# A change to a kernel

A Trainium2 kernel in raw Bass. Each change is traced through the code before it is run; then its result is given, and at the end why.

## The inputs

From the reference program:

~~~python
D_MODEL = 1024
BATCH = 1
SEQ = 1024
DEPTH = 1
DEC_BATCH = 1
DEC_SEQ = 64
PAST_LEN = 128
CHUNK = 64
EPS = 1e-6
A_HEADS = 8
A_HEAD_DIM = 64
A_WIDTH = A_HEADS * A_HEAD_DIM
BAND_CHUNKS = 8
BAND_PAST = BAND_CHUNKS * CHUNK
BAND_LEN = BAND_PAST + CHUNK
REL_CLIP = 128
MASK_VALUE = -1e30
R_HEADS = 4
R_KEY_DIM = 128
R_VAL_DIM = 128
R_QK_WIDTH = R_HEADS * R_KEY_DIM
R_V_WIDTH = R_HEADS * R_VAL_DIM
ROPE_BASE = 10000.0
P_HEADS = 8
P_KEYS = 128
P_EXPERTS = P_KEYS * P_KEYS
P_QUERY_DIM = 256
P_HALF = P_QUERY_DIM // 2
P_TOPK = 16
P_TOKEN_BLOCK = 128
IN_SIZES = (A_WIDTH, A_WIDTH, A_WIDTH, R_QK_WIDTH, R_QK_WIDTH, R_V_WIDTH, R_V_WIDTH, D_MODEL, D_MODEL)
IN_WIDTH = sum(IN_SIZES)
kernel_name = "streaming_band_attn_retention_peer"
_drawn_inputs = setup_inputs
def setup_inputs(seed: int = 0) -> dict:
    key = jax.random.key(seed)
    ks = jax.random.split(key, 20)
    f32 = jnp.float32
    def nrm(k, shape, scale):
        return jax.random.normal(k, shape, f32) * scale
    rows = min(BAND_PAST, PAST_LEN)
    return {
        "x_prompt": nrm(ks[0], (BATCH, SEQ, D_MODEL), 1.0),
        "x_sample": nrm(ks[1], (DEC_BATCH, DEC_SEQ, D_MODEL), 1.0),
        "cache_attn_k": nrm(ks[2], (DEPTH, DEC_BATCH, rows, A_HEADS, A_HEAD_DIM), 1.0),
        "cache_attn_v": nrm(ks[3], (DEPTH, DEC_BATCH, rows, A_HEADS, A_HEAD_DIM), 1.0),
        "state_retention": nrm(ks[4], (DEPTH, DEC_BATCH, R_HEADS, R_KEY_DIM, R_VAL_DIM), 0.5),
        "mix_norm_g": 1.0 + nrm(ks[5], (DEPTH, D_MODEL), 0.02),
        "w_in": nrm(ks[6], (DEPTH, D_MODEL, IN_WIDTH), D_MODEL ** -0.5),
        "attn_q_norm_g": 1.0 + nrm(ks[7], (DEPTH, A_HEAD_DIM), 0.02),
        "attn_k_norm_g": 1.0 + nrm(ks[8], (DEPTH, A_HEAD_DIM), 0.02),
        "attn_rel_bias": nrm(ks[9], (DEPTH, A_HEADS, 2 * REL_CLIP + 1), 0.1),
        "ret_out_norm_g": 1.0 + nrm(ks[10], (DEPTH, R_HEADS, R_VAL_DIM), 0.02),
        "w_branch_attn": nrm(ks[11], (DEPTH, A_WIDTH, D_MODEL), A_WIDTH ** -0.5),
        "w_branch_ret": nrm(ks[12], (DEPTH, R_V_WIDTH, D_MODEL), R_V_WIDTH ** -0.5),
        "w_out": nrm(ks[13], (DEPTH, D_MODEL, D_MODEL), D_MODEL ** -0.5),
        "ffn_norm_g": 1.0 + nrm(ks[14], (DEPTH, D_MODEL), 0.02),
        "peer_w_query": nrm(ks[15], (DEPTH, D_MODEL, P_HEADS * P_QUERY_DIM), D_MODEL ** -0.5),
        "peer_sub_keys": nrm(ks[16], (DEPTH, P_HEADS, 2, P_KEYS, P_HALF), P_HALF ** -0.5),
        "peer_expert_u": nrm(ks[17], (DEPTH, P_EXPERTS, D_MODEL), D_MODEL ** -0.5),
        "peer_expert_v": nrm(ks[18], (DEPTH, P_EXPERTS, D_MODEL), P_HEADS ** -0.5),
    }
def setup_inputs(seed=0):
    import zlib
    import numpy as np
    out = dict(_drawn_inputs(seed))
    spreads = {}
    factors = {'attn_q_norm_g': 8.0,
     'attn_k_norm_g': 2.981,
     'attn_rel_bias': 3.928,
     'ret_out_norm_g': 3.522,
     'cache_attn_k': 8.0,
     'cache_attn_v': 8.0,
     'ffn_norm_g': 3.274}
    for name, (base, spread) in spreads.items():
        noise = np.random.default_rng([zlib.crc32(name.encode()), seed]).standard_normal(out[name].shape)
        drawn = base * np.exp(spread * noise) if base else spread * noise
        out[name] = jnp.asarray(drawn.astype(out[name].dtype))
    for name, factor in factors.items():
        out[name] = (out[name] * factor).astype(out[name].dtype)
    return out
~~~

## The kernel

This version passes the check below. Parts that the changes do not touch are left out, as marked.

~~~python
import math
from contextlib import ExitStack
import numpy as np
import concourse.bass as bass
from concourse import mybir
F32 = mybir.dt.float32
BF16 = mybir.dt.bfloat16
F32R = mybir.dt.float32r
U32 = mybir.dt.uint32
ALU = mybir.AluOpType
ACT = mybir.ActivationFunctionType
AX = mybir.AxisListType
P = 128
# ... lines 14 to 16 left out
NP = SEQ // P
NT = NP + 1
TOK = SEQ + DEC
TPAD = NT * P
# ... lines 21 to 24 left out
BT = BAND // P
# ... lines 26 to 31 left out
KSCALE = float(RD) ** -0.5
PH, PK, TOPK = 8, 128, 16
HC = 2 * PH
SLOTS = PH * TOPK
LOWEST = -3.0e38
CHUNK = 64
NS = 3
N0 = NS * P
HS = 64
# ... lines 41 to 43 left out
def at(start, size):
    return slice(start, start + size) if isinstance(start, int) else bass.ds(start, size)
def after(eng, sem, value):
    if not isinstance(value, int) or value > 0:
        eng.wait_ge(sem, value)
# ... lines 49 to 69 left out
def project(nc, d):
    NB = ZW // 512
    GR = 3
    GN = NT // GR
    with Stage(nc, "prj") as s:
# ... lines 75 to 78 left out
        ms = s.sb("ms", [P, NT])
        rs = s.sb("rs", [P, NT])
# ... lines 81 to 85 left out
        zo = s.sb("zo", [P, NT, 512])
        sq = zo[:, NT - 2:NT, :].rearrange("p a b -> p (a b)")
# ... lines 88 to 101 left out
        def _(sp):
# ... lines 103 to 117 left out
            with sp.Fori(1, NB) as b:
# ... lines 119 to 127 left out
        def _(act):
# ... lines 129 to 140 left out
            def high_w(b, slot, chunks=range(CH)):
                for c in chunks:
                    act.wait_ge(w_in[c % 2], 32 * b + 16 * (c // 2) + 16)
                    after(act, z_ready, NT * (b - 1))
                    nc.scalar.copy(w_hi[:, slot, 2 * c:2 * c + 2, :], w_raw[:, c % 2, :, :]).then_inc(w_hi_ready, 1)
            def out(b, tiles):
                for i in tiles:
                    act.wait_ge(z_ready, NT * b + i + 1)
                    after(act, z_stored[i // GN], 16 * b)
                    nc.scalar.copy(zo[:, i, :], zp[:, bank(i), :]).then_inc(z_out, 1)
                    if i % GN == GN - 1:
                        act.wait_ge(z_out, NT * b + i + 1)
                        act.dma_start(z_v[:, i - GN + 1:i + 1, at(b * 512, 512)],
                                      zo[:, i - GN + 1:i + 1, :]).then_inc(z_stored[i // GN], 16)
            def step(b, slot, last=False):
# ... lines 156 to 161 left out
                out(b, range(5, NT))
# ... lines 163 to 173 left out
            with act.Fori(0, NB // 2 - 1) as pair:
                step(2 * pair + 1, 1)
                step(2 * pair + 2, 0)
# ... lines 177 to 181 left out
        def _(dve):
            V = nc.vector
            def norm(g):
                dve.wait_ge(squared, GN * g + GN)
                V.tensor_scalar(ms[:, GN * g:GN * g + GN], ms[:, GN * g:GN * g + GN], 1.0 / D, EPS, ALU.mult, ALU.add
                                ).then_inc(mean_ready, 1)
                dve.wait_ge(rs_ready, g + 1)
                for u in range(GN):
                    i = GN * g + u
                    after(dve, turned, 2 * (i - GN) + 2)
                    V.scalar_tensor_tensor(out=h[:, u, :], in0=x[:, g % 2, u, :], scalar=rs[:, i:i + 1], in1=gain[:, :],
                                           op0=ALU.mult, op1=ALU.mult).then_inc(h_ready, 1)
# ... lines 194 to 213 left out
            with dve.Fori(1, NB // 2) as pair:
                low_w(2 * pair, 0)
                low_w(2 * pair + 1, 1)
            low_w(NB - 1, 0)
        @block.tensor
        def _(pe):
# ... lines 220 to 230 left out
            def multiply(b, slot, tiles=range(NT)):
                for i in tiles:
                    if isinstance(b, int) and b == 0:
                        pe.wait_ge(hT_lo_ready, 2 * i + 2)
                    before = i + 4 - NT if i < 4 else i - 4 if i < 8 else -1
                    after(pe, z_out, NT * b + before + 1)
                    for k in range(KD):
                        if i == 0 and k % 2 == 0:
                            pe.wait_ge(w_lo_ready, CH * b + k // 2 + 1)
                        for n, (p, q) in enumerate(passes):
# ... lines 241 to 250 left out
            with pe.Fori(0, NB // 2) as pair:
                multiply(2 * pair + 1, 1)
                multiply(2 * pair + 2, 0)
def gammas():
    return [1.0 - 2.0 ** (-5.0 - h) for h in range(RH)]
def mix(nc, d):
    with Stage(nc, "mix") as s:
# ... lines 258 to 297 left out
        S = s.pb("S", [P, 2, 1024])
# ... lines 299 to 306 left out
        names = """ident_in w_a_in w_r_in w_o_in bias_in bias_turned const_in cache_in za_in zqk_in zvg_in zg_in x_in state_in
# ... lines 308 to 317 left out
            k_stored v_stored x2_stored h2_stored h2_kept state_stored""".split()
# ... lines 319 to 331 left out
        def steps(eng, step):
            for i in range(BT):
                step(i, i)
            with eng.Fori(BT, NP - 1) as i:
# ... lines 336 to 340 left out
        def has(i):
            return not isinstance(i, int) or 0 <= i < NT
        def sample(i):
            return isinstance(i, int) and i == NP
        KEPT = NP - 1 - 2
        def keeps(i):
            return not isinstance(i, int) or i < KEPT
# ... lines 348 to 350 left out
        def _(sp):
# ... lines 352 to 377 left out
            def step(i, past):
                m = i - 1
                row = i * P if isinstance(i, int) else sp.snap((i + 1 - BT) * P)
# ... lines 381 to 389 left out
                if has(i + 1):
                    load_z(i + 1)
                    if not isinstance(i, int) or i + 1 >= BT:
                        if isinstance(i, int):
# ... lines 394 to 403 left out
                if isinstance(i, int) and i == 0:
# ... lines 405 to 407 left out
                if isinstance(i, int) and i == 0:
                    sp.wait_ge(bias_set, AH)
                    sp.dma_start(w_o[:, :, :], w_v[2]).then_inc(w_o_in, 16)
                if isinstance(i, int) and i == NP - 1:
                    sp.wait_ge(state_ready, RH * NP)
                    sp.dma_start(d["nsp"].rearrange("h d e -> d h e"), state[:, 0, :, :]).then_inc(state_stored, 16)
                if sample(i):
                    sp.wait_ge(state_ready, RH * NT)
# ... lines 416 to 418 left out
            with sp.Fori(BT, NP - 1) as i:
# ... lines 420 to 429 left out
            sp.wait_ge(x2_stored, 16 * NT)
# ... lines 431 to 435 left out
        def _(pool):
            nc.gpsimd.memset(half[:, :], -0.5).then_inc(halves_set, 1)
            pool.wait_ge(halves_set, 1)
            def prepare(m):
# ... lines 440 to 444 left out
                nc.gpsimd.tensor_tensor(sq[:, :], za[:, 0:2 * AW], za[:, 0:2 * AW], ALU.mult).then_inc(qk_squared, 1)
# ... lines 446 to 448 left out
            def rotary(m):
# ... lines 450 to 455 left out
                cos = cs[:, 0:1, :].broadcast_to([P, 2 * RH, RD // 2])
                sin = cs[:, 1:2, :].broadcast_to([P, 2 * RH, RD // 2])
                for n, (a, ta, b, tb, op, out) in enumerate(((x1, cos, x2_, sin, ALU.subtract, rot[:, :, 0:RD // 2]),
                                                             (x1, sin, x2_, cos, ALU.add, rot[:, :, RD // 2:RD]))):
                    nc.gpsimd.tensor_tensor(pa, a, ta, ALU.mult).then_inc(rot_part, 1)
                    nc.gpsimd.tensor_tensor(pb_, b, tb, ALU.mult).then_inc(rot_part, 1)
# ... lines 462 to 465 left out
            def step(i, past):
                if has(i):
                    pool.wait_ge(rotated, i + 1)
                    pool.wait_ge(rk_turned, i + 1)
                    kdec = k_dec[:, 1 if sample(i) else 0, :].rearrange("p (h o) -> p h o", o=1).broadcast_to([P, RH, RD])
                    nc.gpsimd.tensor_tensor(rot[:, RH:, :], rot[:, RH:, :], kdec, ALU.mult).then_inc(k_decayed, 1)
                if has(i + 1):
                    prepare(i + 1)
                if has(i):
# ... lines 475 to 479 left out
                    nc.gpsimd.tensor_tensor(sq[:, 0:RW], ro[:, :], ro[:, :], ALU.mult).then_inc(r_squared, 1)
# ... lines 481 to 495 left out
        def _(act):
            def prepare(m):
# ... lines 498 to 503 left out
                for odd in range(2):
                    rows = slice(64 * odd, 64 * odd + 64)
                    nc.scalar.copy(qpad[rows, odd:AH:2, :], four(X[rows, 1, :])).then_inc(q_padded, 1)
# ... lines 507 to 582 left out
            act.wait_ge(h2_stored, 16 * NT)
        @block.vector
        def _(dve):
            V = nc.vector
            def norms_mean(m):
                dve.wait_ge(qk_squared, m + 1)
                V.tensor_reduce(qk_ms[:, :], sq[:, :].rearrange("p (h e) -> p h e", e=AD), AX.X, ALU.add).then_inc(qk_summed, 1)
                dve.wait_ge(qk_summed, m + 1)
                V.tensor_scalar(qk_ms[:, :], qk_ms[:, :], 1.0 / AD, EPS, ALU.mult, ALU.add).then_inc(qk_mean, 1)
            def norms_scale(m):
# ... lines 593 to 596 left out
                if not isinstance(m, int) or m > BT:
                    dve.wait_ge(k_stored, 16 * (m - BT) + 16)
                V.tensor_tensor(qk[:, :].rearrange("p (h e) -> p h e", e=AD), za[:, 0:2 * AW].rearrange("p (h e) -> p h e", e=AD),
                                qk_rs[:, :].rearrange("p (h o) -> p h o", o=1).broadcast_to([P, 2 * AH, AD]), ALU.mult
# ... lines 601 to 603 left out
                gq = g_qk[:, :, :].rearrange("p c (o e) -> p c o e", o=1).broadcast_to([P, 2, AH, AD])
                V.tensor_tensor(qk4, qk4, gq, ALU.mult).then_inc(qk_ready, 1)
            def step(i, past):
                st = 1 if sample(i) else 0
                b0 = (BT - past) * P
                def softmax(h):
                    if has(i):
# ... lines 611 to 614 left out
                        V.tensor_tensor_reduce(out=sc[:, h % 2, 0:W], in0=S[:, h % 2, 0:W], in1=bias8[:, h, b0:b0 + W],
                                               scale=-float(AD) ** -0.5, scalar=-LOWEST, op0=ALU.add, op1=ALU.min,
                                               accum_out=neg_max[:, h:h + 1]).then_inc(softmax_in, 1)
                def gate(n):
                    if has(i - 1):
                        dve.wait_ge(gates_ready, i)
                        dve.wait_ge(branch_ready, 4 * (i - 1) + n + 1)
                        V.tensor_tensor(zg[:, n * 512:(n + 1) * 512], zg[:, n * 512:(n + 1) * 512], X[:, (2, 0, 1, 2)[n], :],
                                        ALU.mult).then_inc(gated, 1)
                softmax(0)
                softmax(1)
                if has(i - 2):
                    dve.wait_ge(f_rs_ready, i - 1)
                    V.scalar_tensor_tensor(out=sq[:, :], in0=x[:, :], scalar=f_rs[:, 0:1], in1=g_f[:, :],
                                           op0=ALU.mult, op1=ALU.mult).then_inc(h2_ready, 1)
                if has(i):
                    dve.wait_ge(rq_ready, i + 1)
                    V.tensor_tensor(rqdT[:, :, :], rqT[:, :, :], q_dec[:, :, :], ALU.mult).then_inc(rqd_ready, 1)
                    dve.wait_ge(inner_ready, i + 1)
                    V.tensor_tensor(inner[:, :, :], heads4(X[:, 0, :]), decay[:, :, :], ALU.mult).then_inc(inner_scaled, 1)
                    dve.wait_ge(r_gate_in, i + 1)
                    V.tensor_tensor(r_gate[:, :], r_gate[:, :], zvg[:, RW:2 * RW], ALU.mult).then_inc(r_silu, 1)
                softmax(2)
                if has(i):
                    dve.wait_ge(update_ready, i + 1)
                    for h in range(RH):
                        g_l = gammas()[h] ** (DEC if sample(i) else P)
                        V.scalar_tensor_tensor(out=state[:, st, h, :], in0=state[:, st, h, :], scalar=g_l,
                                               in1=X[:, 1, h * RD:(h + 1) * RD], op0=ALU.mult, op1=ALU.add).then_inc(state_ready, 1)
# ... lines 644 to 651 left out
                if has(i):
                    dve.wait_ge(r_squared, i + 1)
                    V.tensor_reduce(r_ms[:, :], heads4(sq[:, 0:RW]), AX.X, ALU.add).then_inc(r_summed, 1)
                    dve.wait_ge(r_summed, i + 1)
                    V.tensor_scalar(r_ms[:, :], r_ms[:, :], 1.0 / RD, EPS, ALU.mult, ALU.add).then_inc(r_mean, 1)
                softmax(6)
                gate(3)
                if has(i - 1):
                    dve.wait_ge(gated, 4 * i)
                    V.tensor_tensor(zg[:, 0:D], zg[:, 0:D], zg[:, D:2 * D], ALU.add).then_inc(merged, 1)
# ... lines 662 to 664 left out
                if has(i):
                    dve.wait_ge(r_rs_ready, i + 1)
                    dve.wait_ge(ret_out, i + 1)
                    V.tensor_tensor(heads4(ro[:, :]), heads4(ro[:, :]),
                                    r_rs[:, :].rearrange("p (h o) -> p h o", o=1).broadcast_to([P, RH, RD]), ALU.mult).then_inc(r_scaled, 1)
                    dve.wait_ge(r_scaled, i + 1)
                    V.tensor_tensor(ro[:, :], ro[:, :], g_r[:, :], ALU.mult).then_inc(r_gained, 1)
                    dve.wait_ge(r_gained, i + 1)
                    dve.wait_ge(r_silu, i + 1)
                    V.tensor_tensor(ro[:, :], ro[:, :], r_gate[:, :], ALU.mult).then_inc(r_ready, 1)
# ... lines 675 to 678 left out
                    V.tensor_tensor(oa[:, :].rearrange("p (h e) -> p h e", e=AD), M[:, :].rearrange("p (h e) -> p h e", e=AD),
                                    rden[:, :].rearrange("p (h o) -> p h o", o=1).broadcast_to([P, AH, AD]), ALU.mult
                                    ).then_inc(oa_ready, 1)
                if has(i - 1):
                    dve.wait_ge(x_in, 16 * i)
                    for n in range(2):
                        dve.wait_ge(proj_ready, 2 * (i - 1) + n + 1)
                        V.tensor_tensor(x[:, n * 512:(n + 1) * 512], x[:, n * 512:(n + 1) * 512], X[:, (2, 0)[n], :],
                                        ALU.add).then_inc(x2_ready, 1)
# ... lines 688 to 690 left out
                    V.tensor_tensor_reduce(out=sq[:, :], in0=x[:, :], in1=x[:, :], scale=1.0, scalar=0.0, op0=ALU.mult, op1=ALU.add,
                                           accum_out=f_ms[:, 0:1]).then_inc(f_squared, 1)
                    dve.wait_ge(f_squared, i)
                    V.tensor_scalar(f_ms[:, :], f_ms[:, :], 1.0 / D, EPS, ALU.mult, ALU.add).then_inc(f_mean, 1)
            norms_mean(0)
            for h in range(AH):
                dve.wait_ge(bias_turned, h + 1)
                V.tensor_scalar(bias8[:, h, :], S[:, h % 2, 0:BW], float(AD) ** 0.5, None, ALU.mult).then_inc(bias_set, 1)
# ... lines 699 to 709 left out
        def _(pe):
# ... lines 711 to 734 left out
            def step(i, past):
                st = 1 if sample(i) else 0
                first = 0 if isinstance(i, int) and i < BT or sample(i) else (i - BT) * P
                n_keys = past + 1
                def scores(h):
                    if has(i) and h < AH:
                        W = width(i, past)
                        after(pe, p_out, AH * i + h - 1)
                        last = mm(S[:, h % 2, 0:min(W, 512)], qpad[:, h, :], keysT[:, h // 2, at(first, min(W, 512))])
                        if W > 512:
                            last = mm(S[:, h % 2, 512:W], qpad[:, h, :], keysT[:, h // 2, at(first + 512, W - 512)])
# ... lines 746 to 753 left out
                def values(h):
                    if has(i):
# ... lines 756 to 759 left out
                        for k in range(n_keys):
                            w_ = DEC if sample(i) and k == 1 else P
                            vt = k if sample(i) or isinstance(i, int) and i < BT else i - BT + k
# ... lines 763 to 787 left out
                def branch(n):
                    if not has(i - 1):
                        return
                    if isinstance(i, int) and i == 1 and n % 2 == 0:
# ... lines 792 to 822 left out
                def project_half(n):
                    if has(i - 1):
                        if isinstance(i, int) and i == 1 and n == 0:
# ... lines 826 to 881 left out
                    turn_q(i + 1)
                values(7)
                if has(i + 1):
                    turn_k(i + 1)
                project_half(1)
            pe.wait_ge(ident_in, 32)
            pe.wait_ge(bias_in, 16)
            for h in range(AH):
                after(pe, bias_set, h - 1)
                mm(S[:, h % 2, 0:512], flip[:, :], bias_rev[:, h, 0:512])
                mm(S[:, h % 2, 512:BW], flip[:, :], bias_rev[:, h, 512:BW]).then_inc(bias_turned, 1)
                if h == 5:
                    turn_q(0)
                    turn_k(0)
            pe.wait_ge(q_padded, 2)
            pe.wait_ge(bias_set, AH)
            steps(pe, step)
def route(nc, d):
    COVER = ((0, 0, 1, 16), (16, 1, 3, 8), (40, 4, 4, 4), (56, 8, 8, 1))
    assert all(any(a0 <= a < a0 + n and (a + 1) * (w + 1) > TOPK for _, a0, n, w in COVER) for a in range(TOPK))
    CANDS = 64
    GROUPS = ((0,), (1, 2), (3, 4), (5, 6), (7, 8))
    GT = 2
    GW = GT * P
    def beside(t):
        g = next(n for n, tiles in enumerate(GROUPS) if t in tiles)
        u, n = t - GROUPS[g][0], len(GROUPS[g])
        return g, u, range(HC * u // n, HC * (u + 1) // n) if g + 1 < len(GROUPS) else ()
    with Stage(nc, "rt") as s:
        wq = s.sb("wq", [P, KD, 2 * PH * PK])
        keys = s.sb("keys", [P, HC, PK])
        h2T = s.sb("h2T", [P, 2, KD, GW])
        qT = s.sb("qT", [P, 2, HC, GW])
        sc = s.sb("sc", [P, GT, HC, PK])
        ident = s.sb("ident", [P, P])
        iota16 = s.sb("iota16", [P, TOPK])
        places = s.sb("places", [P, TOPK, SLOTS], BF16)
        tv = s.sb("tv", [P, PH, 2, TOPK])
        ti = s.sb("ti", [P, PH, 2, TOPK], U32)
        tf = s.sb("tf", [P, 2, TOPK, PH], BF16)
        cand = s.sb("cand", [P, PH, CANDS])
        bv = s.sb("bv", [P, PH, TOPK])
        bi = s.sb("bi", [P, PH, TOPK], U32)
        part = s.sb("part", [P, 2, SLOTS], U32)
        place = s.sb("place", [P, 3, TOPK, PH], BF16)
        ab = s.sb("ab", [P, 2, TOPK, PH], BF16)
        row = s.sb("row", [P, 4, TOPK, PH], BF16)
        hit = s.sb("hit", [P, 2, TOPK, SLOTS], BF16)
        shift = s.sb("shift", [P, PH, TOPK])
        out = s.sb("out", [P, 3, SLOTS])
        eid = s.sb("eid", [P, SLOTS], U32)
        den = s.sb("den", [P, 2, PH])
        outT = s.sb("outT", [P, 3, P])
        mark = s.sb("mark", [P, 1])
        qp = s.pb("qp", [P, 3, 512])
        sp_ = s.pb("sp", [P, 4, 512])
# ... lines 938 to 947 stand in the diff
        @block.sync
        def _(sp):
            h2_v = d["h2T"].rearrange("(k p) t -> p k t", p=P)
            w_v = d["w_q"].rearrange("(k p) n -> p k n", p=P)
            for g, tiles in enumerate(GROUPS):
                after(sp, q_ready, HC * (g - 1))
                sp.dma_start(h2T[:, g % 2, :, 0:len(tiles) * P], h2_v[:, :, tiles[0] * P:(tiles[-1] + 1) * P]).then_inc(h2_in[g % 2], 16)
                if g == 0:
                    for c in range(4):
                        sp.dma_start(wq[:, :, c * 512:(c + 1) * 512], w_v[:, :, c * 512:(c + 1) * 512]).then_inc(w_in[c], 16)
                        if c == 0:
                            sp.dma_start(keys[:, :, :], d["keys"]).then_inc(const_in, 16)
                            sp.dma_start(ident[:, :], d["ident"]).then_inc(const_in, 16)
        @block.gpsimd
# ... lines 962 to 967 stand in the diff
            def queries_out(g, part):
                for hc in part:
                    act.wait_ge(q_ready, HC * g + hc + 1)
                    n = len(GROUPS[g]) * P
                    nc.scalar.copy(qT[:, g % 2, hc, 0:n], qp[:, hc % 3, 0:n]).then_inc(q_out, 1)
            def exp(t):
                act.wait_ge(shifted, t + 1)
                nc.scalar.activation(shift[:, :, :], shift[:, :, :], ACT.Exp).then_inc(expd, 1)
            def store(t):
# ... lines 977 to 983 stand in the diff
                n = t - NS
                act.wait_ge(out_turned, n + 2)
                act.wait_ge(stored, 16 * n + 16)
                nc.scalar.copy(outT[:, :, :], tp[:, 0:3 * P].rearrange("p (c t) -> p c t", c=3)).then_inc(outT_ready, 1)
                act.wait_ge(outT_ready, n + 1)
                c0, c1 = max(t * P, S0), min(t * P + P, TOK)
                act.dma_start(d["route"][:, :, c0 - S0:c1 - S0], outT[:, :, c0 - t * P:c1 - t * P]).then_inc(stored, 16)
            queries_out(0, range(HC))
            for t in range(NT):
                for b in range(4):
                    act.wait_ge(s_ready, 4 * t + b + 1)
                    act.wait_ge(found16, HC * t + HC)
                    nc.scalar.copy(sc[:, t % GT, 4 * b:4 * b + 4, :].rearrange("p h k -> p (h k)"), sp_[:, b, :]).then_inc(s_out, 1)
                if t:
                    exp(t - 1)
                g, _, part = beside(t)
                queries_out(g + 1, part)
                if t:
                    store(t - 1)
            exp(NT - 1)
            store(NT - 1)
            act.wait_ge(stored, 16 * (NT - NS) + 16)
            act.wait_ge(kept, 32 * NS + 32)
        @block.vector
        def _(dve):
            V = nc.vector
            dve.sem_inc(found16, GT * HC)
            dve.wait_ge(iota_set, 1)
            V.tensor_copy(places[:, :, :], iota16[:, :].rearrange("p (a o) -> p a o", o=1).broadcast_to([P, TOPK, SLOTS])
                          ).then_inc(tables, 1)
            dve.wait_ge(tables, 1)
            def take_wait():
                V.memset(mark[:, :], 0.0)
            def tile(t, u, first=False):
                dve.wait_ge(s_out, 4 * t + 4)
# ... lines 1019 to 1026 stand in the diff
                    V.max_index(ti[:, h // 2, h % 2, 0:8], tv[:, h // 2, h % 2, 0:8], sc[:, u, h, :]).then_inc(found8, 1)
                dve.wait_ge(found8, HC * t + HC)
                take_wait()
                for h in range(HC):
                    V.match_replace(sc[:, u, h, :], tv[:, h // 2, h % 2, 0:8], sc[:, u, h, :], LOWEST).then_inc(cut8, 1)
                dve.wait_ge(cut8, HC * t + HC)
                take_wait()
                for h in range(HC):
                    V.max(tv[:, h // 2, h % 2, 8:16], sc[:, u, h, :]).then_inc(top16, 1)
                dve.wait_ge(top16, HC * t + HC)
# ... lines 1037 to 1048 stand in the diff
                take_wait()
                flat = lambda h: cand[:, h, :]
                for h in range(PH):
                    V.max(bv[:, h, 0:8], flat(h)).then_inc(best8, 1)
                dve.wait_ge(best8, PH * t + PH)
                take_wait()
                for h in range(PH):
                    V.max_index(bi[:, h, 0:8], bv[:, h, 0:8], flat(h)).then_inc(bfound8, 1)
                dve.wait_ge(bfound8, PH * t + PH)
                take_wait()
                for h in range(PH):
                    V.match_replace(flat(h), bv[:, h, 0:8], flat(h), LOWEST).then_inc(bcut8, 1)
                dve.wait_ge(bcut8, PH * t + PH)
                take_wait()
                for h in range(PH):
                    V.max(bv[:, h, 8:16], flat(h)).then_inc(best16, 1)
                dve.wait_ge(best16, PH * t + PH)
                take_wait()
                for h in range(PH):
                    V.max_index(bi[:, h, 8:16], bv[:, h, 8:16], flat(h)).then_inc(bfound16, 1)
                dve.wait_ge(bfound16, PH * t + PH)
                V.tensor_tensor(shift[:, :, :], bv[:, :, :], bv[:, :, 0:1].broadcast_to([P, PH, TOPK]),
                                ALU.subtract).then_inc(shifted, 1)
                bi2 = bi[:, :, :].rearrange("p h k -> p (h k)")
                V.tensor_single_scalar(part[:, 0, :], bi2, 3, ALU.logical_shift_right).then_inc(split, 1)
                V.tensor_single_scalar(part[:, 1, :], bi2, 2, ALU.logical_shift_right).then_inc(split, 1)
                V.tensor_copy(place[:, 2, :, :], bi2.rearrange("p (h k) -> p k h", h=PH)).then_inc(placed, 1)
                dve.wait_ge(split, 2 * t + 2)
                for c in range(2):
                    V.tensor_copy(place[:, c, :, :], part[:, c, :].rearrange("p (h k) -> p k h", h=PH)).then_inc(placed, 1)
                dve.wait_ge(placed, 3 * t + 3)
                V.tensor_scalar(row[:, 0, :, :], place[:, 0, :, :], -1.0, 0.0, ALU.add, ALU.max).then_inc(a_done, 1)
                dve.wait_ge(a_done, 3 * t + 1)
                V.scalar_tensor_tensor(out=row[:, 1, :, :], in0=place[:, 1, :, :], scalar=-6.0, in1=row[:, 0, :, :],
                                       op0=ALU.add, op1=ALU.max).then_inc(a_done, 1)
                dve.wait_ge(a_done, 3 * t + 2)
                V.scalar_tensor_tensor(out=ab[:, 0, :, :], in0=place[:, 2, :, :], scalar=-48.0, in1=row[:, 1, :, :],
                                       op0=ALU.add, op1=ALU.max).then_inc(a_done, 1)
                dve.wait_ge(a_done, 3 * t + 3)
                V.tensor_scalar(row[:, 2, :, :], ab[:, 0, :, :], 8.0, 8.0, ALU.mult, ALU.add).then_inc(b_done, 1)
                V.tensor_scalar(row[:, 3, :, :], ab[:, 0, :, :], 4.0, 24.0, ALU.mult, ALU.add).then_inc(b_done, 1)
                dve.wait_ge(b_done, 6 * t + 1)
                V.scalar_tensor_tensor(out=row[:, 0, :, :], in0=ab[:, 0, :, :], scalar=16.0, in1=row[:, 2, :, :],
                                       op0=ALU.mult, op1=ALU.min).then_inc(b_done, 1)
                dve.wait_ge(b_done, 6 * t + 2)
                V.scalar_tensor_tensor(out=row[:, 1, :, :], in0=ab[:, 0, :, :], scalar=48.0, in1=row[:, 3, :, :],
                                       op0=ALU.add, op1=ALU.min).then_inc(b_done, 1)
                dve.wait_ge(b_done, 6 * t + 4)
# ... lines 1097 to 1131 stand in the diff
                V.reciprocal(den[:, 1, :], den[:, 0, :]).then_inc(recip, 1)
                dve.wait_ge(recip, t + 1)
# ... lines 1134 to 1145 stand in the diff
            pe.sem_inc(out_turned, 1)
            def queries(g, part):
                for hc in part:
                    if hc == 0:
                        pe.wait_ge(h2_in[g % 2], 16 * (g // 2) + 16)
                    if g == 0 and hc % 4 == 0:
                        pe.wait_ge(w_in[hc // 4], 16)
                    after(pe, q_out, HC * g + hc - (2 if hc else 0))
                    for k in range(KD):
                        n = len(GROUPS[g]) * P
                        last = nc.tensor.matmul(qp[:, hc % 3, 0:n], wq[:, k, hc * PK:(hc + 1) * PK], h2T[:, g % 2, k, 0:n],
                                                start=(k == 0), stop=(k == KD - 1))
                    last.then_inc(q_ready, 1)
            def scores(t):
                g, u, _ = beside(t)
                for hc in range(HC):
                    if u == 0:
                        pe.wait_ge(q_out, HC * g + hc + 1)
                    if hc % 4 == 0:
                        after(pe, s_out, 4 * t + hc // 4 - 3)
                    last = nc.tensor.matmul(sp_[:, hc // 4, (hc % 4) * PK:(hc % 4 + 1) * PK], qT[:, g % 2, hc, u * P:(u + 1) * P],
                                            keys[:, hc, :], start=True, stop=True)
                    if hc % 4 == 3:
                        last.then_inc(s_ready, 1)
# ... lines 1170 to 1176 stand in the diff
                last.then_inc(out_turned, 1)
            queries(0, range(HC))
            pe.wait_ge(const_in, 32)
            for t in range(NT):
                scores(t)
                g, _, part = beside(t)
                queries(g + 1, part)
                if t:
                    turn(t - 1)
            turn(NT - 1)
def spread(nc, d):
    B = 8
    BANKS = 4
    with Stage(nc, "spr") as s:
        rt = s.sb("rt", [P, 3, NTD * P])
        place = s.sb("place", [P, 2, NTD * P], BF16)
        iota = s.sb("iota", [P, P])
        iotas = s.sb("iotas", [P, P, B], BF16)
        hot_i = s.sb("hot_i", [P, 2, P, B], BF16)
        hot_j = s.sb("hot_j", [P, 2, P, B], BF16)
        rows = s.sb("rows", [P, 2, B, P])
        cols = s.sb("cols", [P, 2, B, P])
        g = s.sb("g", [P, 2, PK, P])
        gp = s.pb("gp", [P, BANKS, B * P])
        rt_in, iota_set, tables = s.sem("rt_in"), s.sem("iota_set"), s.sem("tables")
        hot_i_ready, hot_j_ready = s.sem("hot_i_ready"), s.sem("hot_j_ready")
        rows_ready, cols_ready = s.sem("rows_ready"), s.sem("cols_ready")
        spread_ready, g_out = s.sem("spread_ready"), s.sem("g_out")
        g_stored = [s.sem("g_stored0"), s.sem("g_stored1")]
        FREE = 2
        block = s.block()
        def tiles(eng, body):
            with eng.Fori(0, NTD // 2) as pair:
                body(2 * pair, 0, pair, P)
                body(2 * pair + 1, 1, pair, P)
            body(NTD - 1, 0, NTD // 2, P)
        def steps(t, n):
            return enumerate([t * (P // B) + q for q in range(n // B)])
        @block.sync
        def _(sp):
            sp.dma_start(rt[:, :, :], d["route"]).then_inc(rt_in, 16)
            sp.sem_inc(g_stored[0], 16)
            sp.sem_inc(g_stored[1], 16)
            def body(t, slot, pair, n):
                sp.wait_ge(g_out, t * (P // B) + n // B + BANKS)
                sp.dma_start(d["gates"].rearrange("j i t -> i j t")[:, :, at(t * P, n)],
                             g[:, slot, :, 0:n]).then_inc(g_stored[slot], 16)
            tiles(sp, body)
            sp.wait_ge(g_stored[0], 16 * (NTD // 2) + 32)
            sp.wait_ge(g_stored[1], 16 * (NTD // 2) + 16)
        @block.gpsimd
        def _(pool):
            nc.gpsimd.iota(iota[:, :], [[1, P]], base=0, channel_multiplier=0,
                           allow_small_or_imprecise_dtypes=True).then_inc(iota_set, 1)
        @block.vector
        def _(dve):
            dve.wait_ge(iota_set, 1)
            nc.vector.tensor_copy(iotas[:, :, :], iota[:, :].rearrange("p (k o) -> p k o", o=1).broadcast_to([P, P, B])
                                  ).then_inc(tables, 1)
            dve.wait_ge(rt_in, 16)
            nc.vector.tensor_copy(place[:, :, :], rt[:, 0:2, :]).then_inc(tables, 1)
            dve.wait_ge(tables, 2)
            def body(t, slot, pair, n):
                for q, step in steps(t, n):
                    tok = t * P + q * B
                    number = lambda c: place[:, c, at(tok, B)].rearrange("p (o b) -> p o b", o=1).broadcast_to([P, P, B])
# ... lines 1243 to 1247 left out
                    nc.vector.tensor_tensor(cols[:, q % 2, :, :], hot_j[:, q % 2, :, :].rearrange("p k b -> p b k"),
                                            rt[:, 2, at(tok, B)].rearrange("p (b o) -> p b o", o=1).broadcast_to([P, B, P]),
                                            ALU.mult).then_inc(cols_ready, 1)
            tiles(dve, body)
        @block.tensor
        def _(pe):
            pe.sem_inc(spread_ready, FREE)
            def body(t, slot, pair, n):
                for q, step in steps(t, n):
# ... lines 1257 to 1259 left out
                    for b in range(B):
                        last = nc.tensor.matmul(gp[:, q % BANKS, b * P:(b + 1) * P], rows[:, q % 2, b, :], cols[:, q % 2, b, :],
# ... lines 1262 to 1265 left out
        def _(act):
            act.sem_inc(rows_ready, FREE)
            act.sem_inc(g_out, BANKS)
            def body(t, slot, pair, n):
                act.wait_ge(g_stored[slot], 16 * pair + 16)
                def copy_rows(q, step):
                    act.wait_ge(hot_i_ready, step + 1)
                    act.wait_ge(spread_ready, step + 1)
                    nc.scalar.copy(rows[:, q % 2, :, :], hot_i[:, q % 2, :, :].rearrange("p k b -> p b k")).then_inc(rows_ready, 1)
# ... lines 1275 to 1284 left out
def experts(nc, d):
    NQ = PK // 2
# ... lines 1287 to 1290 left out
    PARTS = ((NS, SLOTS // 2),) + tuple((t, SLOTS) for t in range(NS))
# ... lines 1292 to 1294 left out
    PICKS = START[NP_]
# ... lines 1296 to 1309 left out
    with Stage(nc, "exp") as s:
# ... lines 1311 to 1321 left out
        eid = s.sb("eid", [P, PICKS], U32)
# ... lines 1323 to 1328 left out
        names = """h2_in0 h2_in1 h2_in2 h2_in3 h2_hi_ready h2_lo_ready acc_in u_in0 u_in1 v_in0 v_in1 g_in0 g_in1
            u_hi_ready u_lo_ready v_hi_ready v_lo_ready up_ready gelu_ready prod_ready am_hi_ready am_lo_ready
            down_ready added y_stored eid_in gate_in own_in0 own_in1 taken dot_gelu weighed now_set now_out
            half_zeroed half_ready own_stored""".split()
# ... lines 1333 to 1344 left out
        def load_picks(eng, out, src, sem):
            eng.dma_start(out[:, 0:N0].rearrange("p (t s) -> p t s", s=SLOTS),
                          src[0:NS, :, :].rearrange("t p s -> p t s")).then_inc(sem, 16)
            for c in range(2):
                eng.dma_start(out[HS * c:HS * c + HS, N0:PICKS], src[NS, 0:HS, HS * c:HS * c + HS]).then_inc(sem, 16)
        @block.sync
        def _(sp):
            load_picks(sp, eid, d["eid"], eid_in)
            for c in range(2):
                sp.dma_start(own[HS * c:HS * c + HS, 0, :], d["h2"][N0:N0 + HS, :]).then_inc(own_in[0], 16)
            def load(j, slot):
# ... lines 1356 to 1358 left out
                sp.dma_start(v_raw[:, slot, :], d["v"].rearrange("(i j) e -> j i e", j=PK)[at(j, 1), :, :]
                             .rearrange("o i e -> i (o e)")).then_inc(v_in[slot], 16)
                after(sp, prod_ready, NG * j - 2)
                sp.dma_start(gt[:, slot, :], d["gates"][at(j, 1), :, :].rearrange("o i t -> i (o t)")).then_inc(g_in[slot], 16)
# ... lines 1363 to 1368 left out
            with sp.Fori(1, NQ) as q:
# ... lines 1370 to 1380 left out
        def _(pool):
# ... lines 1382 to 1389 left out
            def fetch(n):
# ... lines 1391 to 1394 left out
                nc.gpsimd.indirect_dma_start(
                    out=ring[:, n % RING, :], out_offset=None, in_=d["u_rows"] if n < PICKS else d["v"],
                    in_offset=bass.IndirectOffsetOnAxis(ap=eid[:, c:c + 1], axis=0)).then_inc(row_in[n % RING], 16)
# ... lines 1398 to 1422 left out
        def _(act):
# ... lines 1424 to 1444 left out
            def turn_over(q):
# ... lines 1446 to 1462 left out
                elif q == FIRST[p] + 3 and 1 <= p < PHASES - 1:
# ... lines 1464 to 1468 left out
                    rows = P if t < NS else HS
                    act.dma_start(own[0:rows, r % 2, :], d["h2" if r < NP_ else "x2"][t * P:t * P + rows, :]
# ... lines 1471 to 1475 left out
            def step(q, half, first=False, next_u=True):
                if not first:
# ... lines 1478 to 1480 left out
                if not first:
# ... lines 1482 to 1495 left out
            for q in range(NQ):
                step(q, q % 2, first=q == 0, next_u=q < NQ - 1)
            gelu(PK - 1, 1)
            high_am(PK - 1, 1, 1, 1, NQ - 1)
# ... lines 1500 to 1504 left out
        def _(dve):
# ... lines 1506 to 1509 left out
            def product(j, g):
# ... lines 1511 to 1514 left out
                V.tensor_tensor(pr[:, g, :], up[:, g, 0:GW], gt[:, j % 2, cols(g)], ALU.mult).then_inc(prod_ready, 1)
# ... lines 1516 to 1520 left out
            def add(q, m):
# ... lines 1522 to 1526 left out
                V.tensor_tensor(acc[:, t, c], acc[:, t, c], vp[:, n % 4, :], ALU.add).then_inc(added, 1)
            def begin(p):
# ... lines 1529 to 1535 left out
                if p == NP_ + 1:
                    V.tensor_tensor(own[0:HS, 0, :], own[0:HS, 0, :], now[0:HS, :], ALU.add).then_inc(half_ready, 1)
                    dve.wait_ge(half_ready, 1)
                dve.wait_ge(own_in[p % 2], own_loaded(p))
            def pick(n):
# ... lines 1541 to 1544 left out
                if n < PICKS:
                    V.tensor_tensor_reduce(out=ring[:, r, :], in0=now[:, :], in1=ring[:, r, :], scale=1.0, scalar=0.0,
                                           op0=ALU.mult, op1=ALU.add, accum_out=dot[:, c:c + 1]).then_inc(taken, 1)
                elif n in START:
                    V.scalar_tensor_tensor(out=now[:, :], in0=ring[:, r, :], scalar=dot[:, c:c + 1],
                                           in1=own[:, START.index(n) % 2, :], op0=ALU.mult, op1=ALU.add).then_inc(taken, 1)
                else:
                    dve.wait_ge(taken, n)
                    V.scalar_tensor_tensor(out=now[:, :], in0=ring[:, r, :], scalar=dot[:, c:c + 1], in1=now[:, :],
                                           op0=ALU.mult, op1=ALU.add).then_inc(taken, 1)
            def weigh():
                dve.wait_ge(gate_in, 48)
                dve.wait_ge(dot_gelu, 1)
                V.tensor_tensor(dot[:, :], dot[:, :], gate[:, :], ALU.mult).then_inc(weighed, 1)
                dve.wait_ge(weighed, 1)
            for q in range(NQ):
                left = list(picks_of(q))
                for m in range(ND):
# ... lines 1563 to 1570 left out
                    if q:
                        add(q, m)
# ... lines 1573 to 1585 left out
            product(PK - 1, 1)
            for m in range(ND):
                add(NQ, m)
                if m == 1:
                    low_am(PK - 1, 1)
        @block.tensor
        def _(pe):
            passes = ((0, 0), (0, 1), (1, 0))
            def up_half(q, w):
# ... lines 1595 to 1600 left out
                for k in range(4 * part, 4 * part + 4):
                    if isinstance(q, int) and q == 0 and w < 2:
                        pe.wait_ge(h2_lo_ready, k + 1)
                    for n, (a, b) in enumerate(passes):
# ... lines 1605 to 1608 left out
            def down_part(q, half, m):
# ... lines 1610 to 1617 left out
                for o in range(2):
                    for n, (a, b) in enumerate(passes):
# ... lines 1620 to 1633 left out
            with pe.Fori(1, NQ // 2) as pair:
                step(2 * pair, 0)
                step(2 * pair + 1, 1)
            step(NQ, 0, up_=False)
def consts():
# ... lines 1639 to 1646 left out
    q_dec = np.broadcast_to(g[None, :, None] ** (np.arange(P) + 1.0)[None, None, :], (P, RH, P))
# ... lines 1648 to 1652 left out
def layout(a):
    rel = np.pad(a["attn_rel_bias"][0], ((0, 0), (BAND + P - 1 - CLIP, BAND + P - 1 - CLIP)), mode="edge")[:, ::-1]
    rel = rel[:, :P - 1 + BAND + P]
    u = a["peer_expert_u"][0].reshape(PK, PK, KD, P)
    return {
# ... lines 1658 to 1663 left out
        "keys": a["peer_sub_keys"][0].reshape(HC, PK, P).transpose(2, 0, 1),
        "u": u.transpose(1, 3, 2, 0).reshape(PK, P, KD * PK), "u_rows": a["peer_expert_u"][0],
        "v": a["peer_expert_v"][0],
    }
def program(nc, d):
    for name, shape in (("z", (TPAD, ZW)), ("x2", (TPAD, D)), ("h2T", (D, TPAD)), ("route", (P, 3, NTD * P)),
                        ("gates", (PK, PK, TD)), ("h2", (TPAD, D)), ("gate", (NS + 1, P, SLOTS))):
        d[name] = nc.dram_tensor(f"scratch_{name}", shape, F32, kind="Internal").ap()
    d["eid"] = nc.dram_tensor("scratch_eid", (NS + 1, P, SLOTS), U32, kind="Internal").ap()
# ... lines 1673 to 1695 left out
~~~

## The check

Each version is built for the chip and then run in the instruction-level simulator with its race detector on. The run must end, and the outputs must be finite and agree with the reference within bounds. A version can fail by a data race, a semaphore race, a deadlock, NaN or inf, wrong values, a read of memory that it has not written, or a refusal by the build. The simulator fills memory that was never written with NaN and refuses most reads of bytes that still belong to an earlier tile.

## Change 1, to the kernel above

~~~diff
--- before.py
+++ after.py
@@ -938,10 +938,10 @@
         tp = s.pb("tp", [P, 512])
         names = """const_in w_in0 w_in1 w_in2 w_in3 h2_in0 h2_in1 iota_set q_ready q_out s_ready s_out
             top8 found8 cut8 top16 found16 keyed cand_ready best8 bfound8 bcut8 best16 bfound16
-            split placed a_done b_done hit_ready picked folded tables shifted expd summed recip out_ready out_turned outT_ready stored eid_ready kept""".split()
+            split placed a_done b_done hit_ready picked folded tables shifted expd summed recip out_ready out_turned outT_ready stored eid_ready kept decoded""".split()
         (const_in, w_in0, w_in1, w_in2, w_in3, h2_in0, h2_in1, iota_set, q_ready, q_out, s_ready, s_out,
          top8, found8, cut8, top16, found16, keyed, cand_ready, best8, bfound8, bcut8, best16, bfound16,
-         split, placed, a_done, b_done, hit_ready, picked, folded, tables, shifted, expd, summed, recip, out_ready, out_turned, outT_ready, stored, eid_ready, kept
+         split, placed, a_done, b_done, hit_ready, picked, folded, tables, shifted, expd, summed, recip, out_ready, out_turned, outT_ready, stored, eid_ready, kept, decoded
          ) = [s.sem(n) for n in names]
         h2_in, w_in = (h2_in0, h2_in1), (w_in0, w_in1, w_in2, w_in3)
         block = s.block()
@@ -962,6 +962,25 @@
         def _(pool):
             nc.gpsimd.iota(iota16[:, :], [[1, TOPK]], base=0, channel_multiplier=0,
                            allow_small_or_imprecise_dtypes=True).then_inc(iota_set, 1)
+            def decode(t):
+                for c in range(2):
+                    pool.wait_ge(hit_ready, 2 * t + c + 1)
+                    pool.wait_ge(keyed, 2 * t + c + 1)
+                    h4 = hit[:, c, :, :].rearrange("p a (k h) -> p a k h", h=PH)
+                    nc.gpsimd.tensor_tensor(h4, h4, tf[:, c, :, :].rearrange("p a (o h) -> p a o h", o=1)
+                                            .broadcast_to([P, TOPK, TOPK, PH]), ALU.mult).then_inc(picked, 1)
+                pool.wait_ge(picked, 2 * t + 2)
+                for n, rows in enumerate((8, 4, 2)):
+                    nc.gpsimd.tensor_tensor(hit[:, :, 0:rows, :], hit[:, :, 0:rows, :], hit[:, :, rows:2 * rows, :], ALU.add
+                                            ).then_inc(folded, 1)
+                    pool.wait_ge(folded, 3 * t + n + 1)
+                if t <= NS + 1:
+                    after(pool, eid_ready, t)
+                if t > NS:
+                    pool.wait_ge(out_turned, t - NS + 1)
+                nc.gpsimd.tensor_tensor(out[:, 0:2, :], hit[:, :, 0, :], hit[:, :, 1, :], ALU.add).then_inc(decoded, 1)
+            for t in range(NT):
+                decode(t)
         @block.scalar
         def _(act):
             act.sem_inc(stored, 16)
@@ -977,7 +996,7 @@
                 if t <= NS:
                     act.wait_ge(eid_ready, t + 1)
                     act.dma_start(d["eid"][t, :, :], eid[:, :]).then_inc(kept, 16)
-                    act.wait_ge(out_ready, 2 * t + 2)
+                    act.wait_ge(out_ready, t + 1)
                     act.dma_start(d["gate"][t, :, :], out[:, 2, :]).then_inc(kept, 16)
                 if t < NS:
                     return
@@ -1019,8 +1038,6 @@
                 take_wait()
                 for h in range(HC):
                     V.max(tv[:, h // 2, h % 2, 0:8], sc[:, u, h, :]).then_inc(top8, 1)
-                if not first:
-                    gates(t - 1)
                 dve.wait_ge(top8, HC * t + HC)
                 take_wait()
                 for h in range(HC):
@@ -1037,12 +1054,17 @@
                 take_wait()
                 for h in range(HC):
                     V.max_index(ti[:, h // 2, h % 2, 8:16], tv[:, h // 2, h % 2, 8:16], sc[:, u, h, :]).then_inc(found16, 1)
+                if isinstance(t, int) and 1 <= t <= NS + 1:
+                    numbers(t - 1)
+                if not first:
+                    gates(t - 1)
                 for p0, a0, rows, w in COVER:
                     V.tensor_tensor(cand[:, :, p0:p0 + rows * w].rearrange("p h (a b) -> p h a b", a=rows),
                                     tv[:, :, 0, a0:a0 + rows].rearrange("p h (a o) -> p h a o", o=1).broadcast_to([P, PH, rows, w]),
                                     tv[:, :, 1, 0:w].rearrange("p h (o b) -> p h o b", o=1).broadcast_to([P, PH, rows, w]),
                                     ALU.add).then_inc(cand_ready, 1)
                 dve.wait_ge(found16, HC * t + HC + GT * HC)
+                after(dve, picked, 2 * t)
                 for c in range(2):
                     V.tensor_copy(tf[:, c, :, :], ti[:, :, c, :].rearrange("p h a -> p a h")).then_inc(keyed, 1)
                 dve.wait_ge(cand_ready, len(COVER) * (t + 1))
@@ -1097,35 +1119,23 @@
                 V.tensor_tensor(row[:, 2, :, :], row[:, 0, :, :], row[:, 1, :, :], ALU.min).then_inc(b_done, 1)
                 dve.wait_ge(b_done, 6 * t + 5)
                 V.tensor_tensor(ab[:, 1, :, :], place[:, 2, :, :], row[:, 2, :, :], ALU.subtract).then_inc(b_done, 1)
+                after(dve, decoded, t)
                 for c in range(2):
                     if c == 1:
                         dve.wait_ge(b_done, 6 * t + 6)
                     V.tensor_tensor(hit[:, c, :, :], places[:, :, :],
                                     ab[:, c, :, :].rearrange("p k h -> p (k h)").rearrange("p (o s) -> p o s", o=1)
                                     .broadcast_to([P, TOPK, SLOTS]), ALU.is_equal).then_inc(hit_ready, 1)
-                for c in range(2):
-                    dve.wait_ge(hit_ready, 2 * t + c + 1)
-                    dve.wait_ge(keyed, 2 * t + c + 1)
-                    h4 = hit[:, c, :, :].rearrange("p a (k h) -> p a k h", h=PH)
-                    V.tensor_tensor(h4, h4, tf[:, c, :, :].rearrange("p a (o h) -> p a o h", o=1).broadcast_to([P, TOPK, TOPK, PH]),
-                                    ALU.mult).then_inc(picked, 1)
-                dve.wait_ge(picked, 2 * t + 2)
-                V.tensor_tensor(hit[:, :, 0:8, :], hit[:, :, 0:8, :], hit[:, :, 8:16, :], ALU.add).then_inc(folded, 1)
-                dve.wait_ge(folded, 3 * t + 1)
-                V.tensor_tensor(hit[:, :, 0:4, :], hit[:, :, 0:4, :], hit[:, :, 4:8, :], ALU.add).then_inc(folded, 1)
-                dve.wait_ge(folded, 3 * t + 2)
-                V.tensor_tensor(hit[:, :, 0:2, :], hit[:, :, 0:2, :], hit[:, :, 2:4, :], ALU.add).then_inc(folded, 1)
+            def numbers(t):
+                dve.wait_ge(decoded, t + 1)
+                after(dve, kept, 32 * t)
+                V.scalar_tensor_tensor(out=eid[:, :], in0=out[:, 0, :], scalar=float(PK), in1=out[:, 1, :],
+                                       op0=ALU.mult, op1=ALU.add).then_inc(eid_ready, 1)
+            def gates(t):
                 if isinstance(t, int) and t <= NS + 1:
                     after(dve, kept, 32 * t)
                 if not isinstance(t, int) or t > NS:
                     dve.wait_ge(out_turned, t - NS + 1)
-                dve.wait_ge(folded, 3 * t + 3)
-                V.tensor_tensor(out[:, 0:2, :], hit[:, :, 0, :], hit[:, :, 1, :], ALU.add).then_inc(out_ready, 1)
-                if isinstance(t, int) and t <= NS:
-                    dve.wait_ge(out_ready, 2 * t + 1)
-                    V.scalar_tensor_tensor(out=eid[:, :], in0=out[:, 0, :], scalar=float(PK), in1=out[:, 1, :],
-                                           op0=ALU.mult, op1=ALU.add).then_inc(eid_ready, 1)
-            def gates(t):
                 dve.wait_ge(expd, t + 1)
                 V.tensor_reduce(den[:, 0, :], shift[:, :, :], AX.X, ALU.add).then_inc(summed, 1)
                 dve.wait_ge(summed, t + 1)
@@ -1134,12 +1144,8 @@
                 V.tensor_tensor(out[:, 2, :].rearrange("p (k h) -> p h k", h=PH), shift[:, :, :],
                                 den[:, 1, :].rearrange("p (h o) -> p h o", o=1).broadcast_to([P, PH, TOPK]), ALU.mult).then_inc(out_ready, 1)
             tile(0, 0, first=True)
-            for t in range(1, NS + 1):
+            for t in range(1, NT):
                 tile(t, t % 2)
-            tile(NS + 1, (NS + 1) % 2)
-            with dve.Fori((NS + 1) // 2, NT // 2) as pair:
-                tile(2 * pair + 1, 1)
-                tile(2 * pair + 2, 0)
             gates(NT - 1)
         @block.tensor
         def _(pe):
@@ -1170,7 +1176,8 @@
             def turn(t):
                 if t < NS:
                     return
-                pe.wait_ge(out_ready, 2 * t + 2)
+                pe.wait_ge(out_ready, t + 1)
+                pe.wait_ge(decoded, t + 1)
                 after(pe, outT_ready, t - NS)
                 for c in range(3):
                     last = nc.tensor.transpose(tp[:, c * P:(c + 1) * P], out[:, c, :], ident[:, :])
~~~

### Trace

1. The hunks in order.
- Names: a new semaphore `decoded`.
- Pool: a new `decode(t)` for t = 0..8. It reads and writes `hit`, reads `tf`, writes `out[:, 0:2, :]`, increments `picked`, `folded`, `decoded`, and waits on `hit_ready`, `keyed`, `picked`, `folded`, `eid_ready`, `out_turned`.
- Act `store`: the `out_ready` wait becomes `t + 1`.
- Dve: `gates(t - 1)` leaves the place after the top8 loop.
- Dve: `numbers(t - 1)` and `gates(t - 1)` go after the found16 loop; `after(dve, picked, 2 * t)` goes before the `tf` copies.
- Dve: `after(dve, decoded, t)` before the `hit` writes; the decode block is removed; `numbers` writes `eid`; `gates` takes the `kept` and `out_turned` waits.
- Dve: the `Fori` becomes a Python loop.
- Pe `turn`: waits `out_ready >= t + 1` and `decoded >= t + 1`.

2. Constants. SEQ 1024 gives NP = 8, NT = 9, NS = 3. `range(1, NT)` covers tiles 1..8 with u = t % 2, as the old calls did: 1, 2, 3, 4, then pairs 2 and 3 giving 5, 6, 7, 8. All t are now integers.

3. Operands on Pool. `hit`, `tf`, `out` are all `s.sb` tensors, so no PSUM operand reaches GpSimd. The 4-D broadcast `tensor_tensor` has the same form as the `cos`/`sin` products on gpsimd in `mix`, though those are 3-D. The last add takes bf16 inputs and writes the fp32 `out`; the Trainium skill, GPSIMD Engine Reference, says the ordinary elementwise path computes in fp32. Values are integers below 128 with one hit per column, exact in bf16. Whether the builder limits dims or mixed dtypes on Pool, the Trainium skill does not say; this stays a small open risk.

4. Pool against itself. The Trainium skill, GPSIMD Engine Reference, warns that consecutive Pool instructions are no barrier. The first fold follows `pool.wait_ge(picked, 2 * t + 2)`; each fold is followed by `wait_ge(folded, 3 * t + n + 1)`: 1, 2, 3 at t = 0, and 25, 26, 27 at t = 8. The final add comes after the third wait. Each link has its semaphore.

5. `hit` and `tf` across engines. Dve overwrites `tf` in tile t after `picked >= 2t`, meaning both products of decode(t - 1) are complete. Dve overwrites `hit` after `decoded >= t`, the last reader of decode(t - 1). Pool reads after `hit_ready` and `keyed` at `2t + c + 1`. At t = 0, c = 0, `keyed >= 1` covers the copy into `tf[:, 0]`. Both buffers are ordered in each direction.

6. `out[:, 0:2]` against `numbers`. numbers(t) runs for t = 0..3 inside tiles 1..4 and raises `eid_ready` to 1..4. decode(t) for t <= 4 waits `eid_ready >= t`, so numbers(t - 1) has read first. numbers(t) waits `decoded >= t + 1`. Is there a cycle? decode(t) needs numbers(t - 1), issued in tile t before the `hit` writes of tile t; numbers(t - 1) needs decode(t - 1), which needs only tile t - 1. No cycle there.

7. `out[:, 0:2]` against `turn`. `pe.sem_inc(out_turned, 1)` starts the count at 1; turn(3) makes 2, turn(4) makes 3. decode(4) waits `out_turned >= 2`, so turn(3) has read; decode(8) waits 6, which turn(7) gives. turn(t) waits `decoded >= t + 1`. Closed both ways.

8. `out_ready` counts. Only `gates` increments it now, once per tile, so `t + 1` in `store` and `turn` names gates(t). The final turn(8) needs 9, given by `gates(NT - 1)`, and `decoded >= 9`.

9. `eid` and `out[:, 2]` against the DMAs. store(t) for t <= 3 adds 32 to `kept`. numbers(t) and gates(t) wait `kept >= 32t`, all DMAs of store(t - 1) landed; store(t) cannot add more before numbers(t) gives `eid_ready`. gates(4) waits `kept >= 128` and `out_turned >= 2`. The two DMAs of store(t) are split by the `out_ready` wait: gates(t) waits `kept >= 32t` while the eid DMA of store(t) may be in flight. numbers(t) passed that same value earlier on the dve queue, before store(t) could issue, so the later wait is already met. The final `kept >= 32 * NS + 32` is 128, four stores. gates(8) waits `out_turned >= 6`, from turn(7).

10. Progress between dve, act and pe. Act at trip t copies scores after `found16 >= 16t + 16`; with the initial 32 this needs tile t - 2 to have issued its found16 loop. Then come exp(t - 1), queries, and store(t - 1). store(t - 1) waits for numbers(t - 1) and gates(t - 1) in dve tile t, which needs `s_out >= 4t + 4`, already issued, and `expd >= t`, issued. gates(t - 1) needs store(t - 2) from act trip t - 1 and turn(t - 2) from pe trip t - 1, both dependent on tile t - 1 only. Pe trip t issues scores(t), queries, turn(t - 1); scores(t + 1) follows turn(t - 1), which needs gates(t - 1) in tile t. Nothing waits backward.

11. `shift`. Dve writes it in tile t; act's exp(t - 1) and gates(t - 1) use it earlier. gates(t - 1) waits `expd >= t` and is still issued before the `shift` write of tile t. Its last instruction reads `shift` and increments `out_ready`; no dve wait on `out_ready` follows. Is the overwrite ordered? Between them dve waits on `cand_ready`, `best8` and `bfound16`, incremented by later instructions on the same queue, which the Trainium skill, PSUM — Partial Sum Buffer, calls strict FIFO. Several intervening datapath instructions with completion waits separate read and write. `den` in gates(t) is separated from gates(t - 1) by the same chain.

12. Neighbours of the moved calls. The COVER adds read `tv[..., 8:16]`, guarded by the earlier `wait_ge(top16, ...)`; inserting `numbers` and `gates` before them touches none of `tv`, `ti`, `cand`. Removing `gates` after the top8 loop leaves `wait_ge(top8, ...)` and `take_wait()` in place. The `hit` write reads `ab[:, 0]` after `a_done` and `ab[:, 1]` after `b_done >= 6t + 6`. In tile t + 1, `ab` is rewritten while the `is_equal` reads of tile t were formerly covered by dve's own `hit_ready` waits, now removed. `after(dve, picked, 2 * (t + 1))` replaces them: `picked` follows Pool's `hit_ready` waits, so the reads are complete. The old `keyed` wait also protected `ti` against the next tile's `max_index` at 0:8; the `best8` and later completion waits of tile t follow those copies in the queue, which orders them. The old `out_ready` wait before the `eid` write is replaced by `decoded`.

13. Weighing. No certain fault was found, and the arithmetic is unchanged. The riskiest new access is Pool's write of `out[:, 0:2, :]`, shared with dve and pe readers, closed by `after(pool, eid_ready, t)` and `pool.wait_ge(out_turned, t - NS + 1)`. The remaining possible faults are a build refusal of the Pool operand forms and a race report on `ti` from the dropped `keyed` wait. The version is expected to pass.

Verdict before the run: it passes the check (chance of passing: 80 in 100).

### Result

The version passed the check. It also gave the right result on a Trainium2 chip.

## Why change 1 passed

A near version failed with a data race:

~~~text
RaceCondition: Single-core race (core 0)
WRITE(rt_out) without proper synchronization with prior op READ(rt_out) that updates rt_kept to 128, but this WRITE only waited on rt_kept >= 96 since its last clear or decrement (9 increments before that are not counted). The prior op is SDMA packets on HWDGE queue of Activation (qActDynamicHW) engines 0,1,2,3,4,5,6,7,8,9,10,11,12,13,14,15 (#49 on engine 0).
[cut]
~~~

From that version to this one:

~~~diff
--- before.py
+++ after.py
@@ -1145,10 +1145,6 @@
                                 den[:, 1, :].rearrange("p (h o) -> p h o", o=1).broadcast_to([P, PH, TOPK]), ALU.mult).then_inc(out_ready, 1)
             tile(0, 0, first=True)
-            for t in range(1, NS + 1):
+            for t in range(1, NT):
                 tile(t, t % 2)
-            tile(NS + 1, (NS + 1) % 2)
-            with dve.Fori((NS + 1) // 2, NT // 2) as pair:
-                tile(2 * pair + 1, 1)
-                tile(2 * pair + 2, 0)
             gates(NT - 1)
         @block.tensor
~~~

The weak place was `out[:, 2, :]`. `store(t)` sends it to `d["gate"]` by DMA for t = 0..3, after a DMA of `eid`; each of the two adds 16, so `kept` ends at 128. `gates(t)` overwrites it, guarded by `if isinstance(t, int) and t <= NS + 1: after(dve, kept, 32 * t)`. gates(4) must wait for 128, and it is called as `gates(t - 1)` from tile 5.

In the near version tile 5 is `tile(2 * pair + 1, 1)` inside `dve.Fori`. There t is not an int, so the guard emits no `kept` wait. The last one executed is 96, from numbers(3) and gates(3) in tile 4. The remaining waits do not cover the DMA: `out_turned >= 2` covers only the transposes of turn(3), and `expd >= 5` shows that store(3) issued its DMA, not that the DMA completed. This matches the message: a write of `rt_out` that waited on `rt_kept >= 96`, against an Activation-queue DMA that brings it to 128. The message does not name the writer, but the code does: the DMA reads `out[:, 2, :]`, only the last `tensor_tensor` of `gates` writes it, and gates(4) is the first such write after store(3).

The rule comes from the message and the code: the overwrite must be ordered after the DMA's read, here by a wait for the DMA's full completion count. The original kernel was safe because the guard stood in `tile`, and `tile(NS + 1, ...)` was called with an int. `for t in range(1, NT)` makes every t an int. The near version on a chip: not run.

The trace in hindsight. Step 9 decided it ("gates(4) waits `kept >= 128`"), resting on step 2's finding that every t is an integer. The trace did not note that this wait vanishes without the unrolled loop. The run settles step 3's doubt: the build accepts the Pool operand forms. It also shows no race report on `ti` or `shift`, where steps 11 and 12 argued from queue order and later completion waits, not from a wait on the reader.

To carry over. When a wait guarded by `isinstance(t, int)` moves into a function called with a shifted index such as `t - 1`, list for each guarded t whether its call site now lies inside a `Fori`, where the wait is not emitted.
